# A change to a kernel

A Trainium2 kernel in raw Bass. Each change is traced through the code before it is run; then its result is given, and at the end why.

## The inputs

From the reference program:

~~~python
D_MODEL = 2048
BATCH = 1
SEQ = 512
DEPTH = 2
N_MIXERS = 4
MIX_WIDTH = D_MODEL
GROUP_WIDTH = MIX_WIDTH // N_MIXERS
HEAD_DIM = 128
N_HEADS = GROUP_WIDTH // HEAD_DIM
GLA_DK = HEAD_DIM // 2
GLA_DV = HEAD_DIM
GLA_RANK = 16
GLA_GATE_NORM = 16.0
GLA_CHUNK = 64
SWA_KV_HEADS = N_HEADS // 2
SWA_WINDOW = 128
DIFF_DQK = HEAD_DIM // 2
DIFF_BLOCK = 128
GDN_CONV = 4
GDN_CHUNK = 64
NORM_EPS = 1e-6
PROJ_SIZES = (
    N_HEADS * GLA_DK, N_HEADS * GLA_DK, N_HEADS * GLA_DV, GLA_RANK, GROUP_WIDTH,
    N_HEADS * HEAD_DIM, SWA_KV_HEADS * HEAD_DIM, SWA_KV_HEADS * HEAD_DIM, GROUP_WIDTH,
    N_HEADS * 2 * DIFF_DQK, N_HEADS * 2 * DIFF_DQK, N_HEADS * HEAD_DIM, GROUP_WIDTH,
    3 * GROUP_WIDTH, N_HEADS, N_HEADS, GROUP_WIDTH,
)
PROJ_WIDTH = 7192
kernel_name = "hybrid_parallel_heads_gla_swa_diff_gdn"
_drawn_inputs = setup_inputs
def setup_inputs(seed: int = 0) -> dict:
    key = jax.random.key(seed)
    ks = jax.random.split(key, 20)
    f32 = jnp.float32
    nrm = lambda k, shape: jax.random.normal(k, shape, f32)
    dt = jnp.exp(jax.random.uniform(ks[17], (DEPTH, N_HEADS), f32) * (math.log(0.1) - math.log(0.001)) + math.log(0.001))
    return {
        'x': nrm(ks[0], (BATCH, SEQ, D_MODEL)),
        'norm_g': 1.0 + 0.02 * nrm(ks[1], (DEPTH, D_MODEL)),
        'w_in': nrm(ks[2], (DEPTH, D_MODEL, PROJ_WIDTH)) * D_MODEL ** -0.5,
        'w_out': nrm(ks[3], (DEPTH, MIX_WIDTH, D_MODEL)) * MIX_WIDTH ** -0.5,
        'gla_w_lr2': nrm(ks[4], (DEPTH, GLA_RANK, N_HEADS * GLA_DK)) * GLA_RANK ** -0.5,
        'gla_b_lr2': 0.1 * nrm(ks[5], (DEPTH, N_HEADS * GLA_DK)),
        'gla_norm_g': 1.0 + 0.02 * nrm(ks[6], (DEPTH, GLA_DV)),
        'swa_q_norm_g': 1.0 + 0.02 * nrm(ks[7], (DEPTH, HEAD_DIM)),
        'swa_k_norm_g': 1.0 + 0.02 * nrm(ks[8], (DEPTH, HEAD_DIM)),
        'swa_sinks': nrm(ks[9], (DEPTH, N_HEADS)),
        'diff_q_norm_g': 1.0 + 0.02 * nrm(ks[10], (DEPTH, DIFF_DQK)),
        'diff_k_norm_g': 1.0 + 0.02 * nrm(ks[11], (DEPTH, DIFF_DQK)),
        'diff_lambda': 0.1 * nrm(ks[12], (DEPTH, 4, DIFF_DQK)),
        'diff_subln_g': 1.0 + 0.02 * nrm(ks[13], (DEPTH, HEAD_DIM)),
        'gdn_conv_w': nrm(ks[14], (DEPTH, GDN_CONV, 3 * GROUP_WIDTH)) * GDN_CONV ** -0.5,
        'gdn_A_log': jnp.log(jax.random.uniform(ks[15], (DEPTH, N_HEADS), f32, 1.0, 16.0)),
        'gdn_dt_bias': dt + jnp.log(-jnp.expm1(-dt)),
        'gdn_norm_g': 1.0 + 0.02 * nrm(ks[16], (DEPTH, HEAD_DIM)),
    }
def setup_inputs(seed=0):
    import zlib
    import numpy as np
    out = dict(_drawn_inputs(seed))
    spreads = {}
    factors = {'gla_b_lr2': 3.2,
     'gla_norm_g': 6.782,
     'swa_q_norm_g': 8.0,
     'swa_k_norm_g': 8.0,
     'diff_q_norm_g': 8.0,
     'diff_k_norm_g': 8.0,
     'diff_lambda': 4.35,
     'diff_subln_g': 8.0,
     'gdn_norm_g': 7.168,
     'swa_sinks': 64.0}
    for name, (base, spread) in spreads.items():
        noise = np.random.default_rng([zlib.crc32(name.encode()), seed]).standard_normal(out[name].shape)
        drawn = base * np.exp(spread * noise) if base else spread * noise
        out[name] = __import__('jax').numpy.asarray(drawn.astype(out[name].dtype))
    for name, factor in factors.items():
        out[name] = (out[name] * factor).astype(out[name].dtype)
    return out
~~~

## The kernel

This version passes the check below. Parts that the changes do not touch are left out, as marked.

~~~python
import math
from contextlib import ExitStack
import concourse.bass as bass
import numpy as np
from concourse import mybir
F32 = mybir.dt.float32
F32R = mybir.dt.float32r
U8 = mybir.dt.uint8
ALU = mybir.AluOpType
ACT = mybir.ActivationFunctionType
AX = mybir.AxisListType
P = 128
DEPTH, SEQ, D_MODEL = 2, 512, 2048
TILES = SEQ // P
# ... lines 15 to 38 left out
SLOT = dict(dq=4, dk=5, dv=8, dz=3, bz=4, az=5, aq=6, av=7, bq=8, bkv=9, cq=3, ck=11, cv=12, cz=5)
Y_TURNED = dict(dz=10, az=13)
FIRST_SLOT, SLOTS = 3, 11
GDN_STAGES = dict(dz=4, bz=10, az=10, aq=9, av=9)
CONV = dict(dq=10, dk=11, dv=12)
# ... lines 44 to 50 left out
BLK = 32
GAP = 9
class Steps:
    def __init__(self, sem, steps, before=0):
        self.sem, self.steps, self.before = sem, steps, before
# ... lines 56 to 58 left out
    def at(self, layer, step):
        return layer * len(self.steps) + (self.before + self.place[step])
    def before_layer(self, layer):
        return layer * len(self.steps) + self.before
    def one(self, step):
        assert self.steps[self.given % len(self.steps)] == step, (self.steps[self.given % len(self.steps)], step)
        self.given += 1
        return 1
def names(fmt, *ranges):
    out = [""]
    for r in ranges:
        out = [f"{a}{'.' if a else ''}{x}" for a in out for x in r]
    return [fmt + x for x in out] if fmt else out
T = range(TILES)
H = range(HEADS)
SUBST = range(BLK - 2, 0, -1)
TWOS = range(TILES // 2)
def gdn_pe():
# ... lines 77 to 83 stand in the diff
    return out
def gdn_act():
    out = []
    for u in TWOS:
        a, b = 2 * u, 2 * u + 1
        out += [f"{t}.{x}" for t in (a, b) for x in "sqk ex lnk rk irk".split()]
        out += [f"{t}.cut{i}" for t in (a, b) for i in range(P // BLK)] + ([f"{t}.gate" for t in T] if u == 0 else [])
        if u:
            out += [f"{a-1}.lno", f"{a-1}.ro"]
        out += [f"u{u}.y", f"u{u}.y7", f"u{u}.tt0", f"{a}.sqq", f"u{u}.tt2", f"{b}.sqq", f"{a}.sqo", f"{a}.lno", f"{a}.ro", f"{b}.sqo"]
# ... lines 94 to 106 stand in the diff
        out += [f"{a-1}.{x}" for x in y] if u else [f"{t}.g3" for t in T]
        out += [f"u{u}.xt", f"{b}.vn", f"u{u}.x", f"{a}.qn"]
        out += [f"u{u}.tt1", f"{b}.r", f"{b}.qn"] + ([f"{a}.{x}" for x in "rn0 rn1 rn2 rn qs".split()] if u else []) + [f"{a}.w"]
# ... lines 110 to 118 stand in the diff
QUADS = range(P // BLK)
GLA_DVE = ("g gh gl qd ki".split() + [f"qk{r}{c}" for r in QUADS for c in QUADS] +
           [f"d{j}{c}" for j in range(2) for c in QUADS] +
           "at0 at1 u0 s00 s01 u1 s10 s11 g3 redo y0 y1 y2 y3".split())
def swa_pe():
    out = []
    for t in T:
        out += ([f"{t-1}.pv"] if t else []) + [f"{t}.{x}" for x in "tr s0 s1 pt0 pt1".split()]
    return out + [f"{TILES-1}.pv"]
SWA_ACT = "gate qT kT p0 p1 p2 p3 es PT0".split()
SWA_DVE = "b0 b1 b2 b3 mx mxs nm es g3 den rd PT1 y0 y1 y2 y3".split()
TURNED = "q0 q1 k0 k1".split()
NORM_ACT = "bq bk cq ck lnb lnc rb rc".split()
NORM_DVE = "redb redc bq bk cq ck".split()
TWO_HEADS = 2
def dif_pe():
    out = []
    for t in reversed(T):
        if t < TWO_HEADS:
            out += [f"{t}.{x}" for x in "s0 s1 t0 v0 t1 v1".split()]
        else:
            out += [f"{t}.{x}" for x in "s0 s1 t0 v0 s2 t1 v1 s3 t2 v2 t3 v3".split()]
    return out
def dif_act():
    out = []
    for t in reversed(T):
        old = [f"{t+1}.lno", f"{t+1}.ro"] if t < TILES - 1 else []
        if t < TWO_HEADS:
            out += [f"{t}.{x}" for x in "gate p00 p01 p10 p11".split()] + old
            out += [f"{t}.{x}" for x in "p20 p21 p30 p31 wT0 wT1 sqo".split()]
        else:
            out += [f"{t}.{x}" for x in "gate p00 p01".split()] + old + [f"{t}.wT0"]
            out += [f"{t}.{x}" for h in H[1:] for x in (f"p{h}0", f"p{h}1", f"wT{h}")] + [f"{t}.sqo"]
    return out + ["0.lno", "0.ro"]
def dif_dve():
    out = []
    for t in reversed(T):
        redo, y = ([f"{t+1}.redo"], [f"{t+1}.y{h}" for h in H]) if t < TILES - 1 else ([], [])
        if t < TWO_HEADS:
            out += [f"{t}.{x}" for x in "b00 b01 b10 b11 m0".split()] + redo
            out += [f"{t}.{x}" for x in "b20 b21 b30 b31 m1 r0 c0 w0 w1".split()] + y
            out += [f"{t}.{x}" for x in "r1 c1 w2 w3 g3 os".split()]
        else:
            out += [f"{t}.{x}" for x in "b00 b01 m00 m01".split()] + redo
            out += [f"{t}.{x}" for x in "r0 c0 w0 b10 b11 m10 m11".split()] + y
            out += [f"{t}.{x}" for x in "r1 c1 w1".split()]
            out += [f"{t}.{x}" for h in H[2:] for x in (f"b{h}0", f"b{h}1", f"m{h}0", f"m{h}1", f"r{h}", f"c{h}", f"w{h}")]
            out += [f"{t}.g3", f"{t}.os"]
    return out + [f"0.{x}" for x in "redo y0 y1 y2 y3".split()]
def hybrid_trunk(nc, x, wstream, wsmall, pcol, prow, wlr, cf, masks, out, rows, hops):
    ctx = ExitStack()
    with ctx:
# ... lines 171 to 183 left out
        general = sb("general", [P, 2, GW])
# ... lines 185 to 196 left out
        decs = sb("decs", [P, 3, TILES, HEADS])
# ... lines 198 to 200 left out
        def slot(n):
            return slots[:, n - FIRST_SLOT]
# ... lines 203 to 211 left out
        ident = cf_sb[:, 0:128]
        upto, after, upto_all, after_all = (cf_sb[:, 128 * i:128 * i + 128] for i in range(1, 5))
# ... lines 214 to 224 left out
        def cols(ap, n=128, parts=P):
            return ap.unsqueeze(2).broadcast_to([parts, ap.shape[1], n])
# ... lines 227 to 229 left out
        mh = [m.rearrange("p (h c) -> p h c", h=HEADS) for m in mix]
        U = dict(S=unit(8, 0), W=unit(8, 1), R=(unit(8, 3), unit(7, 3)), QS=(unit(8, 2), gen[1]),
                 KE=(unit(9, 0), unit(9, 1)), QK=(unit(9, 2), unit(9, 3)), NT=(unit(7, 0), unit(7, 1)),
# ... lines 233 to 248 left out
        gs = [dict(ss=general[:, 0, 64 * i:64 * i + 8], lnk=general[:, 0, 64 * i + 8:64 * i + 12],
                   rk=general[:, 0, 64 * i + 12:64 * i + 16], irk=general[:, 0, 64 * i + 16:64 * i + 20],
                   nb=general[:, 0, 64 * i + 20:64 * i + 24], cq=general[:, 0, 64 * i + 24:64 * i + 28],
                   redo=general[:, 0, 64 * i + 28:64 * i + 32], mo=general[:, 0, 64 * i + 32:64 * i + 36])
# ... lines 253 to 272 left out
        ss, rs = stat[:, 0:16], stat[:, 16:32]
# ... lines 274 to 318 left out
        S_ACT = Steps(sem("setup_act"), ["lnr", "rrow", "half", "eb", "aab", "ea", "la", "A", "L", "LT", "decs"] +
# ... lines 320 to 323 left out
        CONV_DVE = Steps(sem("conv_dve"), [x for c in ("dq", "dk", "dv") for b in range(5)
                                           for x in ([f"{c}{b}{s}" for s in ("t2", "t1", "t0")] if b < 4 else []) +
                                           ([f"{c}{b-1}mul"] if b else [])])
        CONV_ACT = Steps(sem("conv_act"), [x for c in ("dq", "dk", "dv")
                                           for x in [f"{c}{b}t3" for b in range(4)] + [f"{c}{b}" for b in range(4)]])
        D_PE = Steps(sem("gdn_pe"), gdn_pe())
        D_ACT = Steps(sem("gdn_act"), gdn_act())
        D_DVE = Steps(sem("gdn_dve"), gdn_dve())
# ... lines 332 to 425 left out
        def _(pe):
# ... lines 427 to 432 left out
            def project(l, q, kt0, kts, act_kt, turned=False, ahead=None, mixer=None, stages=1, skip=0,
                        spread=1.0, last_of=True):
                slots_n, given = int(spread * 2 * (kts - skip)), 0
                for k in range(kts):
# ... lines 437 to 441 left out
                    for b in range(4):
                        if k == 0:
                            pe.wait_ge(acc_free, acc_free_value(l, q, b))
                        c = slice(b * P, b * P + P)
# ... lines 446 to 466 left out
            def gdn(l):
                q, k, v = (slot(CONV[c]) for c in ("dq", "dk", "dv"))
                def quarters():
                    for x in range(2):
                        for g in range(2):
                            for j in range(2):
                                for r in range(2):
                                    n = 2 * g + x
                                    yield (x, n, 2 * g + r, slice(CH * j, CH * j + CH), j, slice(CH * r, CH * r + CH), r,
                                           slice(CH * n, CH * n + CH))
                def done(step, last):
                    last.then_inc(D_PE.sem, D_PE.one(step))
                def dve_at(step):
# ... lines 480 to 489 stand in the diff
                    done(f"{t}.{step}", last)
                for u in TWOS:
                    a, b = 2 * u, 2 * u + 1
                    ka, qa, kb, qb = (s[:, :, t * P:t * P + P] for t in (a, b) for s in (k, q))
                    if u:
# ... lines 495 to 510 stand in the diff
                    products(b, 1, kb, qb, "kq")
                    yield
                    for _ in range(GAP):
                        yield
                    dve_at(f"u{u}.in{P // BLK - 1}")
                    plain()
                    for x, n, h, js, j, rs_, r, ns in quarters():
                        last = nc.tensor.matmul(y_out[rs_, j, ns], U["NT"][x][js, h, js], X2[js, n, r],
                                                start=True, stop=True)
                    done(f"u{u}.y", last)
                    for n in range(4):
                        last = nc.tensor.transpose(mh[1][:, n], X2[:, n].rearrange("p r c -> p (r c)"), ident)
                    done(f"u{u}.tx", last)
                    yield
                    act_at(f"u{u}.y")
                    dve_at(f"u{u}.xt")
                    plain()
                    for x, n, h, js, j, rs_, r, ns in quarters():
                        last = nc.tensor.matmul(p_out[js, r, ns], XT2[rs_, n, js], Y2[rs_, j, ns],
                                                start=True, stop=True)
                    done(f"u{u}.q", last)
                    yield
                    dve_at(f"u{u}.x")
                    plain()
                    for x in range(2):
                        for h in H:
                            n, r = 2 * (h // 2) + x, h % 2
                            for j in range(2):
                                js = slice(CH * j, CH * j + CH)
                                nc.tensor.matmul(end_fin[js, 4 * x + h], X2[js, n, r], ident[js, js],
# ... lines 541 to 543 left out
                    done(f"u{u}.fin", last)
                    if u:
                        products(a, 2, ka, U["S"], "ks")
                        products(a, 3, qa, U["S"], "qs")
                    yield
                    act_at(f"u{u}.y7")
                    dve_at(f"u{u}.tt1")
                    plain()
                    for x in range(2):
                        for h in H:
                            last = nc.tensor.matmul(end_pt[0:CH, 4 * x + h], Y7[:, 4 * x + h],
                                                    U["TT"][x][CH:P, h, CH:P], start=True, stop=True)
                    done(f"u{u}.pt", last)
                    yield
                    act_at(f"u{u}.tt2")
                    dve_at(f"{a}.rn" if u else f"{a}.r")
# ... lines 560 to 578 left out
            def gla(l, t):
# ... lines 580 to 582 left out
                else:
                    pe.wait_ge(D_DVE.sem, D_DVE.at(l, f"{TILES-1}.y3"))
# ... lines 585 to 700 left out
                        last = nc.tensor.transpose(mh[2][:, j], Z["S"][h % 2][0][:, P * j:P * j + P], ident)
# ... lines 702 to 774 left out
            def turn_y(l, k):
                src = slot(SLOT[("dz", "az", "bz", "cz")[k // 4]])
# ... lines 777 to 841 left out
        def _(act):
# ... lines 843 to 851 left out
            def rms(l, St, t, ln, r, src, dst, scale, ready):
                ready()
                nc.scalar.activation(dst, src, ACT.Ln, bias=eps_t[:, :], scale=scale).then_inc(St.sem, St.one(ln))
                act.wait_ge(St.sem, St.at(l, ln))
                nc.scalar.activation(dst, dst, ACT.Exp, scale=-0.5).then_inc(St.sem, St.one(r))
# ... lines 857 to 866 left out
            def x_square(l, k):
                if k >= 8 and k % 4 == 0:
                    act.wait_ge(X_DVE.sem, X_DVE.at(l, f"g{k//4-2}"))
                nc.scalar.activation(sq[:, k % 8], xT[:, k], ACT.Square).then_inc(X_ACT.sem, X_ACT.one(f"sq{k}"))
# ... lines 871 to 873 left out
            def x_scale(l):
                s = lambda step: (S_ACT.sem, S_ACT.one(step))
# ... lines 876 to 878 left out
                act.wait_ge(S_ACT.sem, S_ACT.at(l, "lnr"))
# ... lines 880 to 906 left out
            for l in range(DEPTH):
                act.dma_start(wlr_sb[:, :], wlr[l:l + 1].rearrange("a r n -> (a r) n")).then_inc(wlr_in, 16)
                x_scale(l)
                def conv_gate(c):
# ... lines 911 to 918 left out
                    for b in range(4):
                        act.wait_ge(CONV_DVE.sem, CONV_DVE.at(l, f"{c}{b}t0"))
                        if b >= 2:
                            act.wait_ge(CONV_DVE.sem, CONV_DVE.at(l, f"{c}{b-2}mul"))
                        nc.scalar.activation(general[:, b % 2], slot(CONV[c])[:, b], ACT.Tanh) \
# ... lines 924 to 929 left out
                nc.scalar.activation(xr_half[:, :], xr[:, :, 0], ACT.Copy, scale=0.5) \
                    .then_inc(S_ACT.sem, S_ACT.one("half"))
                nc.scalar.activation(beta[:, :, :], small[:, :, 0:HEADS], ACT.Exp, scale=-1.0) \
                    .then_inc(S_ACT.sem, S_ACT.one("eb"))
                act.wait_ge(S_DVE.sem, S_DVE.at(l, "av"))
                t16 = stat[:, 0:16].rearrange("p (t h) -> p t h", t=TILES)
                nc.scalar.activation(t16, small[:, :, HEADS:], ACT.Abs) \
                    .then_inc(S_ACT.sem, S_ACT.one("aab"))
                act.wait_ge(S_ACT.sem, S_ACT.at(l, "aab"))
                nc.scalar.activation(t16, t16, ACT.Exp, scale=-1.0).then_inc(S_ACT.sem, S_ACT.one("ea"))
                act.wait_ge(S_ACT.sem, S_ACT.at(l, "ea"))
                nc.scalar.activation(t16, t16, ACT.Ln, bias=1.0).then_inc(S_ACT.sem, S_ACT.one("la"))
                nc.scalar.activation(sa, prow_all[:, l, PR["alog"]:PR["alog"] + 4], ACT.Exp) \
                    .then_inc(S_ACT.sem, S_ACT.one("A"))
                conv_gate("dk")
                act.wait_ge(S_ACT.sem, S_ACT.at(l, "half"))
                act.wait_ge(S_PE.sem, S_PE.at(l, "dec"))
                nc.scalar.activation(glog[:, :, :].rearrange("p t h -> p (t h)"), mix[3][:, 0:16], ACT.Copy) \
                    .then_inc(S_ACT.sem, S_ACT.one("L"))
                turned_logs = slot(SLOT["bz"])[0:TILES * HEADS, 0, 0:P]
                nc.scalar.activation(turned_logs, mix[2][0:TILES * HEADS, 0:P], ACT.Copy) \
                    .then_inc(S_ACT.sem, S_ACT.one("LT"))
                nc.scalar.activation(decs[:, :, :, :].rearrange("p a t h -> p (a t h)"), mix[3][:, 0:48], ACT.Exp) \
                    .then_inc(S_ACT.sem, S_ACT.one("decs"))
                act.wait_ge(S_ACT.sem, S_ACT.at(l, "LT"))
# ... lines 955 to 959 left out
                def out_scale(t):
                    mo = gs[t % 2]["mo"]
                    act.wait_ge(D_DVE.sem, D_DVE.at(l, f"{t}.mo"))
                    nc.scalar.activation(mo, mo, ACT.Ln).then_inc(D_ACT.sem, D_ACT.one(f"{t}.lno"))
                    act.wait_ge(D_ACT.sem, D_ACT.at(l, f"{t}.lno"))
                    nc.scalar.activation(mo, mo, ACT.Exp, scale=-0.5).then_inc(D_ACT.sem, D_ACT.one(f"{t}.ro"))
                def gdn():
                    w = lambda st, step: act.wait_ge(st.sem, st.at(l, step))
# ... lines 968 to 975 stand in the diff
                        nc.scalar.activation(G["lnk"], G["ss"][:, 4:8], ACT.Ln, bias=eps_t[:, :]) \
                            .then_inc(*s(f"{t}.lnk"))
                        w(D_ACT, f"{t}.lnk")
                        nc.scalar.activation(G["rk"], G["lnk"], ACT.Exp, scale=-1.0).then_inc(*s(f"{t}.rk"))
                        nc.scalar.activation(G["irk"], G["lnk"], ACT.Exp, scale=0.5).then_inc(*s(f"{t}.irk"))
                    def q_squares(t):
                        w(D_DVE, f"{t}.qn")
                        nc.scalar.activation(U["QN"][t], U["QN"][t], ACT.Square).then_inc(*s(f"{t}.sqq"))
                    for u in TWOS:
                        a, b = 2 * u, 2 * u + 1
                        natural(a)
                        yield
                        natural(b)
                        yield
                        for t in (a, b):
                            x = t % 2
                            w(D_DVE, f"{t}.nt3")
                            for i in range(P // BLK):
                                r = slice(BLK * i, BLK * i + BLK)
# ... lines 995 to 1008 left out
                        w(D_PE, f"u{u}.y")
# ... lines 1010 to 1012 left out
                        w(D_PE, f"u{u}.fin")
# ... lines 1014 to 1017 left out
                        w(D_PE, f"u{u}.pt")
# ... lines 1019 to 1022 left out
                        w(D_DVE, f"{a}.o")
                        nc.scalar.activation(U["W"], U["QS"][0], ACT.Square).then_inc(*s(f"{a}.sqo"))
# ... lines 1025 to 1029 left out
                        nc.scalar.activation(U["W"], U["QS"][1], ACT.Square).then_inc(*s(f"{b}.sqo"))
                        yield
                delta = gdn()
                for c, n in GDN_STAGES.items():
                    for _ in range(n - 1):
                        next(delta)
                    if c == "bz":
                        act.wait_ge(D_DVE.sem, D_DVE.at(l, f"{TILES-1}.g3"))
                    if c == "aq":
                        act.wait_ge(D_DVE.sem, D_DVE.at(l, f"{TILES-1}.qk"))
# ... lines 1040 to 1047 left out
                for t in T:
                    w = lambda st, s, t=t: act.wait_ge(st.sem, st.at(l, f"{t}.{s}"))
                    s = lambda step, t=t: (A_ACT.sem, A_ACT.one(f"{t}.{step}"))
# ... lines 1051 to 1073 left out
                def y_hi(k):
                    if k < 12:
                        act.wait_ge(kt_done, kt_value(l, IN_KTS - KT + k))
                    if k < 2 * HEADS:
                        c = ("dz", "az")[k // HEADS]
                        act.wait_ge(Y_DVE.sem, Y_DVE.at(l, f"{c}{P//BLK-1}{P//BLK-1}"))
                        src = slot(Y_TURNED[c])[:, k % HEADS]
                    else:
                        act.wait_ge(S_PE.sem, S_PE.at(l, f"yT{k}"))
                        src = mix[k % 4][:, :]
                    nc.scalar.activation(actT_hi[:, k], src, ACT.Copy, scale=pcv(l, PC["y"] + k)) \
                        .then_inc(S_ACT.sem, S_ACT.one(f"yhi{k}"))
                def squares(t):
                    s = lambda step: (N_ACT.sem, N_ACT.one(f"{t}.{step}"))
                    if t:
                        act.wait_ge(N_DVE.sem, N_DVE.at(l, f"{t-1}.redc"))
                    nc.scalar.activation(W["SQ"][:, 0:4].rearrange("p g c -> p (g c)"), slot(SLOT["bq"])[:, t],
                                         ACT.Square).then_inc(*s("bq"))
                    nc.scalar.activation(W["SQ"][:, 4:6].rearrange("p g c -> p (g c)"),
                                         slot(SLOT["bkv"])[:, t, 0:256], ACT.Square).then_inc(*s("bk"))
                    for i, c in enumerate(("cq", "ck")):
                        nc.scalar.activation(general[:, i], slot(SLOT[c])[:, t], ACT.Square).then_inc(*s(c))
                def inverses(t):
                    each = (("b", ssb, rsb, HD), ("c", ss, rs, DK))
                    for c, src, dst, width in each:
                        act.wait_ge(N_DVE.sem, N_DVE.at(l, f"{t}.red{c}"))
# ... lines 1100 to 1122 left out
                for t in T:
                    w = lambda st, s, t=t: act.wait_ge(st.sem, st.at(l, f"{t}.{s}"))
                    s = lambda step, t=t: (B_ACT.sem, B_ACT.one(f"{t}.{step}"))
# ... lines 1126 to 1175 left out
                def dif_scale(t):
                    act.wait_ge(C_DVE.sem, C_DVE.at(l, f"{t}.redo"))
# ... lines 1178 to 1182 left out
                for t in back:
                    w = lambda st, s, t=t: act.wait_ge(st.sem, st.at(l, f"{t}.{s}"))
                    s = lambda step, t=t: (C_ACT.sem, C_ACT.one(f"{t}.{step}"))
# ... lines 1186 to 1210 left out
                    for h in H if t >= TWO_HEADS else ():
# ... lines 1212 to 1215 left out
                        nc.scalar.activation(Z["WT"][h % 2][:, 0:n], mh[2][:, 0:n], ACT.Copy).then_inc(*s(f"wT{h}"))
                    w(C_DVE, "os")
                    nc.scalar.activation(Z["SQO"], Z["OS"], ACT.Square).then_inc(*s("sqo"))
# ... lines 1219 to 1235 left out
        def _(dve):
# ... lines 1237 to 1281 left out
            def x_total(l, n):
                a = 4 * (n % 2)
                s = lambda step: (X_DVE.sem, X_DVE.one(f"{step}{n}"))
# ... lines 1285 to 1291 left out
            def gate(St, l, t, Zs, tmp):
                dve.wait_ge({id(D_DVE): D_ACT, id(A_DVE): A_ACT, id(B_DVE): B_ACT, id(C_DVE): C_ACT}[id(St)].sem,
# ... lines 1294 to 1307 left out
            for l in range(DEPTH):
                def sw(step):
                    dve.wait_ge(S_DVE.sem, S_DVE.at(l, step))
                def si(step):
                    return S_DVE.sem, S_DVE.one(step)
# ... lines 1313 to 1321 left out
                dve.wait_ge(S_ACT.sem, S_ACT.at(l, "rrow"))
# ... lines 1323 to 1327 left out
                for r in range(P // BLK):
                    rs_ = slice(BLK * r, BLK * r + BLK)
                    last = dve.transpose(xr[rs_], by_block(rrow)[rs_, :, r])
# ... lines 1331 to 1338 left out
                dve.reduce_sum(small[:, :, :], rows_of[:, :, :, RANK:RANK + 2 * HEADS].rearrange("p g t c -> p t c g"),
                               AX.X).then_inc(*si("ba"))
                def taps(c, b):
                    q = CHUNKS.index(c)
                    src, dst = slot(SLOT[c])[:, b], slot(CONV[c])[:, b]
# ... lines 1344 to 1346 left out
                    for i, prev in ((2, None), (1, "t2"), (0, "t1")):
                        if prev:
                            dve.wait_ge(CONV_DVE.sem, CONV_DVE.at(l, f"{c}{b}{prev}"))
                        d = 3 - i
                        dve.scalar_tensor_tensor(dst[:, d:], src[:, 0:SEQ - d], tap[i], dst[:, d:],
                                                 ALU.mult, ALU.add).then_inc(CONV_DVE.sem, CONV_DVE.one(f"{c}{b}t{i}"))
                def decayed(t):
                    for h in H:
                        dve.tensor_scalar(U["EX"][t % 2][:, h], unit(5, t)[:, h], glog[:, t, h:h + 1], 0.0,
                                          ALU.subtract, ALU.min).then_inc(D_DVE.sem, D_DVE.one(f"{t}.dx{h}"))
                def silu(c, b):
                    dst = slot(CONV[c])[:, b]
                    dve.wait_ge(CONV_ACT.sem, CONV_ACT.at(l, f"{c}{b}"))
                    dve.scalar_tensor_tensor(dst, general[:, b % 2], 1.0, dst, ALU.add, ALU.mult) \
                        .then_inc(CONV_DVE.sem, CONV_DVE.one(f"{c}{b}mul"))
                def conv(c):
                    for b in T:
                        taps(c, b)
# ... lines 1365 to 1370 stand in the diff
                if l == 0:
                    lambda_sums()
                dve.wait_ge(S_ACT.sem, S_ACT.at(l, "eb"))
                dve.tensor_scalar(beta[:, :, :], beta[:, :, :], 1.0, None, ALU.add).then_inc(*si("b1"))
                sw("b1")
                dve.reciprocal(beta[:, :, :], beta[:, :, :]).then_inc(*si("beta"))
                sw("beta")
                dve.tensor_scalar(nbeta[:, :, :], beta[:, :, :], -1.0, None, ALU.mult).then_inc(*si("nbeta"))
# ... lines 1379 to 1383 left out
                turned_out("dk")
                taps("dk", 0)
                dve.wait_ge(S_ACT.sem, S_ACT.at(l, "A"))
                t16 = stat[:, 0:16].rearrange("p (t h) -> p t h", t=TILES)
                dve.scalar_tensor_tensor(glog[:, :, :], av, 0.0, t16, ALU.max, ALU.add).then_inc(*si("sp"))
                sw("sp")
                dve.tensor_scalar(glog[:, :, :], glog[:, :, :], -1.0, None, ALU.mult).then_inc(*si("glog"))
                sw("glog")
                dve.tensor_tensor(glog[:, :, :], glog[:, :, :], sa.unsqueeze(1).broadcast_to([P, TILES, HEADS]),
                                  ALU.mult).then_inc(*si("gA"))
                for b in range(1, TILES):
                    taps("dk", b)
                    silu("dk", b - 1)
# ... lines 1397 to 1402 stand in the diff
                conv("dv")
                dve.memset(two_tt, 0.0).then_inc(*si("zero_tt"))
# ... lines 1405 to 1412 stand in the diff
                    dve.reduce_sum(G["redo"], U["W"], AX.X).then_inc(*gi(f"{t}.redo"))
                    gw(D_DVE, f"{t}.redo")
                    dve.scalar_tensor_tensor(G["mo"], G["redo"], 1.0 / HD, G["cq"], ALU.mult, ALU.add) \
                        .then_inc(*gi(f"{t}.mo"))
                def gdn_out(t):
                    gz = slot(SLOT["dz"])[:, t].rearrange("p (h c) -> p h c", h=HEADS)
                    gw(D_ACT, f"{t}.ro")
                    gw(D_DVE, f"{t}.g3")
                    for h in H:
                        dve.scalar_tensor_tensor(gz[:, h], U["QS"][t % 2][:, h], gs[t % 2]["mo"][:, h:h + 1], gz[:, h],
                                                 ALU.mult, ALU.mult).then_inc(*gi(f"{t}.y{h}"))
# ... lines 1424 to 1439 stand in the diff
                    dve.reduce_sum(G["ss"][:, 0:4], U["QN"][t], AX.X).then_inc(*gi(f"{t}.redq"))
                    gw(D_DVE, f"{t}.redq")
                    dve.tensor_scalar(G["cq"], G["ss"][:, 0:4], EPS, EPS * HD, ALU.add, ALU.mult) \
                        .then_inc(*gi(f"{t}.cq"))
                def gates_of(t):
                    G, x = gs[t % 2], t % 2
                    gw(D_ACT, f"{t}.irk")
                    dve.tensor_tensor(G["nb"], nbeta[:, t], G["rk"], ALU.mult).then_inc(*gi(f"{t}.nb"))
                    dve.tensor_tensor(U["EI"][x], U["EX"][x], heads(upto_all), ALU.mult).then_inc(*gi(f"{t}.ei"))
                def gram(t):
                    G, x = gs[t % 2], t % 2
                    gw(D_DVE, f"{t}.nb")
                    gw(D_PE, f"{t}.kk")
                    for h in H:
                        dve.scalar_tensor_tensor(U["NT"][x][:, h], mh[2 + x][:, h], G["nb"][:, h:h + 1],
                                                 U["EX"][x][:, h], ALU.mult, ALU.mult).then_inc(*gi(f"{t}.nt{h}"))
                def masked(t):
                    gw(D_PE, f"{t}.kq")
                    gw(D_DVE, f"{t}.ei")
                    dve.tensor_tensor(U["QK"][t % 2], mh[t % 2], U["EI"][t % 2], ALU.mult).then_inc(*gi(f"{t}.qk"))
                def values_of(t):
                    R = U["R"][t % 2]
                    gw(D_DVE, f"{t}.vn")
                    dve.scalar_tensor_tensor(R, R, 1.0 if t else -1.0, cols(gs[t % 2]["irk"]),
                                             ALU.mult, ALU.mult).then_inc(*gi(f"{t}.r"))
                def old_state(t):
                    R = U["R"][t % 2]
                    gw(D_PE, f"{t}.ks")
                    gw(D_DVE, f"{t}.r")
                    for h in H:
                        dve.scalar_tensor_tensor(R[:, h], mh[2][:, h], decs[:, 0, t, h:h + 1], R[:, h],
                                                 ALU.mult, ALU.subtract).then_inc(*gi(f"{t}.{('rn0', 'rn1', 'rn2', 'rn')[h]}"))
                    gw(D_PE, f"{t}.qs")
                    dve.tensor_tensor(U["QS"][t % 2], mh[3], cols(decs[:, 0, t]), ALU.mult).then_inc(*gi(f"{t}.qs"))
                def new_values(t):
                    gw(D_PE, f"{t}.tr")
                    dve.tensor_tensor(U["W"], mh[0], cols(gs[t % 2]["nb"]), ALU.mult).then_inc(*gi(f"{t}.w"))
                def new_state(t):
                    gw(D_PE, f"{t}.s")
                    if t:
                        for h in H:
                            dve.scalar_tensor_tensor(U["S"][:, h], U["S"][:, h], decs[:, 2, t, h:h + 1], mh[1][:, h],
                                                     ALU.mult, ALU.add).then_inc(*gi(f"{t}.{('s0', 's1', 's2', 's')[h]}"))
                    else:
                        dve.tensor_copy(U["S"], mh[1]).then_inc(*gi(f"{t}.s"))
                def outputs(t):
                    gw(D_PE, f"{t}.o")
                    if t:
                        gw(D_DVE, f"{t}.qs")
                        dve.tensor_tensor(U["QS"][t % 2], mh[0], U["QS"][t % 2], ALU.add).then_inc(*gi(f"{t}.o"))
                    else:
                        dve.tensor_copy(U["QS"][0], mh[0]).then_inc(*gi(f"{t}.o"))
                def block_inverse(u):
                    gw(D_ACT, f"{2*u+1}.cut{P // BLK - 1}")
                    dve.tensor_tensor(N_blk, N_blk, after_blk.unsqueeze(1).broadcast_to([P, 8, BLK]), ALU.mult) \
                        .then_inc(*gi(f"u{u}.up"))
                    gw(D_DVE, f"u{u}.up")
                    dve.tensor_tensor(Y_blk, N_blk, diag_blk.unsqueeze(1).broadcast_to([P, 8, BLK]), ALU.add) \
                        .then_inc(*gi(f"u{u}.first"))
                    done = "first"
                    for i in SUBST:
                        n = BLK - 1 - i
                        gw(D_DVE, f"u{u}.{done}")
                        nc.vector.stream_shuffle(row_blk[:, :, 0:n], Y_blk[:, :, i + 1:], [i] * BLK) \
                            .then_inc(*gi(f"u{u}.row{i}"))
                        gw(D_DVE, f"u{u}.row{i}")
                        dve.tensor_tensor(part_blk[:, :, 0:n], row_blk[:, :, 0:n],
                                          N_blk[:, :, i:i + 1].broadcast_to([P, 8, n]), ALU.mult) \
                            .then_inc(*gi(f"u{u}.part{i}"))
                        gw(D_DVE, f"u{u}.part{i}")
                        dve.tensor_tensor(Y_blk[:, :, i + 1:], part_blk[:, :, 0:n], Y_blk[:, :, i + 1:], ALU.add) \
                            .then_inc(*gi(f"u{u}.sum{i}"))
                        done = f"sum{i}"
                    gw(D_DVE, f"u{u}.{done}")
# ... lines 1514 to 1519 stand in the diff
                    gates_of(a)
                    if u:
                        gdn_mean(a - 1)
                    sums_of(b)
                    dve.memset(X2_cols, 0.0).then_inc(*gi(f"u{u}.xi"))
                    gates_of(b)
                    gram(a)
                    gram(b)
# ... lines 1528 to 1534 stand in the diff
                        gdn_out(a - 1)
                    else:
                        for t in T:
                            gate(D_DVE, l, t, slot(SLOT["dz"])[:, t], slot(SLOT["bz"])[:, t])
                    gw(D_PE, f"u{u}.tx")
                    dve.tensor_copy(XT2, mh[1]).then_inc(*gi(f"u{u}.xt"))
                    turned_tile("dv", b, U["R"][1], "vn")
                    gw(D_PE, f"u{u}.q")
                    plain()
                    dve.copy_predicated(X2_by_r, m_x[LEVELS - 1][:, 0:CH].unsqueeze(1).unsqueeze(1)
                                        .broadcast_to([P, 2, 4, CH]),
                                        p_out.rearrange("p r (n c) -> p r n c", n=4)).then_inc(*gi(f"u{u}.x"))
                    turned_tile("dq", a, U["QN"][a], "qn")
                    gw(D_PE, f"u{u}.fin")
                    dve.tensor_copy(two_tt[CH:P, :, CH:P], end_fin[CH:P]).then_inc(*gi(f"u{u}.tt1"))
                    values_of(b)
                    turned_tile("dq", b, U["QN"][b], "qn")
                    if u:
                        old_state(a)
                    new_values(a)
                    new_state(a)
                    outputs(a)
                    if u + 1 < len(TWOS):
                        decayed(a + 2)
                    q_sums(a)
# ... lines 1560 to 1565 stand in the diff
                        new_state(b)
# ... lines 1567 to 1572 stand in the diff
                dve.memset(V["S"][:, 0], 0.0).then_inc(A_DVE.sem, A_DVE.one("zero_s"))
                dve.memset(V["AT"], 0.0).then_inc(A_DVE.sem, A_DVE.one("zero_a"))
                dve.tensor_copy(V["UPTO"], upto).then_inc(A_DVE.sem, A_DVE.one("upto"))
                def turn_blocks(c, rows):
                    src = slot(SLOT[c]).rearrange("p t (h c) -> p t h c", h=HEADS)
                    dst = slot(Y_TURNED[c]).rearrange("p h (t c) -> p t h c", t=TILES)
                    for r in rows:
                        rs_ = slice(BLK * r, BLK * r + BLK)
                        for f in range(P // BLK):
                            fs = slice(BLK * f, BLK * f + BLK)
                            dve.transpose(dst[fs, :, :, rs_], src[rs_, :, :, fs]) \
                                .then_inc(Y_DVE.sem, Y_DVE.one(f"{c}{r}{f}"))
                for t in T:
                    w = lambda st, s, t=t: dve.wait_ge(st.sem, st.at(l, f"{t}.{s}"))
                    s = lambda step, t=t: (A_DVE.sem, A_DVE.one(f"{t}.{step}"))
                    q, k = slot(SLOT["aq"])[:, t, 0:256], slot(SLOT["aq"])[:, t, 256:512]
                    w(A_ACT, "l")
                    dve.scalar_tensor_tensor(V["G"], mix[1][:, 0:256], 0.0, V["T0"], ALU.min, ALU.subtract) \
                        .then_inc(*s("g"))
                    w(A_DVE, "g")
                    dve.tensor_copy(V["GH"], V["G"]).then_inc(*s("gh"))
                    w(A_DVE, "gh")
                    dve.tensor_tensor(V["GL"], V["G"], V["GH"].bitcast(F32), ALU.subtract).then_inc(*s("gl"))
# ... lines 1596 to 1603 left out
                    for r in QUADS:
                        for c in QUADS:
                            rows, cs = slice(BLK * r, BLK * r + BLK), slice(BLK * c, BLK * c + BLK)
                            dve.transpose(turned[cs, :, rows], both[rows, :, cs]).then_inc(*s(f"qk{r}{c}"))
                    grown = V["EB"].rearrange("p (q c) -> p q c", q=2)
                    for j in range(2):
                        for c in QUADS:
                            rows, cs = slice(CH * j + BLK, CH * j + CH), slice(BLK * c, BLK * c + BLK)
# ... lines 1612 to 1615 left out
                    for i in range(2):
                        plain()
                        dve.copy_predicated(V["AT"][:, i::2], heads(m_upto)[:, 0:2], mh[3 - i][:, i::2]) \
# ... lines 1619 to 1621 left out
                    for j in range(2):
# ... lines 1623 to 1625 left out
                        dve.tensor_tensor(new, mh[j][:, 0:2], old, ALU.add).then_inc(*s(f"u{j}"))
# ... lines 1627 to 1635 left out
                    dve.reduce_sum(ss[:, 0:4], V["SQO"], AX.X).then_inc(*s("redo"))
# ... lines 1637 to 1641 left out
                def y_lo(k):
                    src = slot(Y_TURNED[("dz", "az")[k // HEADS]])[:, k % HEADS] if k < 2 * HEADS else mix[k % 4][:, :]
                    dve.wait_ge(S_ACT.sem, S_ACT.at(l, f"yhi{k}"))
# ... lines 1645 to 1647 left out
                def sums(t):
                    s = lambda step: (N_DVE.sem, N_DVE.one(f"{t}.{step}"))
                    dve.wait_ge(N_ACT.sem, N_ACT.at(l, f"{t}.bk"))
                    dve.reduce_sum(ssb, W["SQ"], AX.X).then_inc(*s("redb"))
                    dve.wait_ge(N_ACT.sem, N_ACT.at(l, f"{t}.ck"))
                    dve.reduce_sum(ss, RQ, AX.X).then_inc(*s("redc"))
                def normalise(t):
                    s = lambda step: (N_DVE.sem, N_DVE.one(f"{t}.{step}"))
# ... lines 1656 to 1658 left out
                    dve.tensor_tensor(q, q, cols(rsb[:, 0:4]), ALU.mult).then_inc(*s("bq"))
                    dve.tensor_tensor(k, k, cols(rsb[:, 4:6]), ALU.mult).then_inc(*s("bk"))
                    dve.wait_ge(N_ACT.sem, N_ACT.at(l, f"{t}.rc"))
                    for i, c in enumerate("qk"):
                        v = slot(SLOT["c" + c])[:, t].rearrange("p (g c) -> p g c", c=DK)
                        dve.tensor_tensor(v, v, cols(rs[:, 8 * i:8 * i + 8], n=DK), ALU.mult).then_inc(*s("c" + c))
# ... lines 1665 to 1679 left out
                for t in T:
                    w = lambda st, s, t=t: dve.wait_ge(st.sem, st.at(l, f"{t}.{s}"))
                    s = lambda step, t=t: (B_DVE.sem, B_DVE.one(f"{t}.{step}"))
# ... lines 1683 to 1690 left out
                    dve.reduce_max(sa, W["SB"][:, :, 0:n], AX.X).then_inc(*s("mx"))
# ... lines 1692 to 1729 left out
                def dif_sum(t):
                    dve.wait_ge(C_ACT.sem, C_ACT.at(l, f"{t}.sqo"))
                    dve.reduce_sum(ss[:, 0:4], Z["SQO"], AX.X).then_inc(C_DVE.sem, C_DVE.one(f"{t}.redo"))
# ... lines 1733 to 1739 left out
                for t in back:
                    w = lambda st, s, t=t: dve.wait_ge(st.sem, st.at(l, f"{t}.{s}"))
                    s = lambda step, t=t: (C_DVE.sem, C_DVE.one(f"{t}.{step}"))
# ... lines 1743 to 1748 left out
                                dve.scalar_tensor_tensor(Z["S"][g][m][:, 256 * i:256 * i + n],
                                                         dist[:, 384 - P * t:384 - P * t + n], -SLOPES_C[h],
                                                         mix[m][:, 256 * i:256 * i + n], ALU.mult, ALU.add) \
# ... lines 1752 to 1766 left out
                            dve.scalar_tensor_tensor(Z["S"][g][0][:, c], Z["S"][g][1][:, c], stat[:, 24 + h:25 + h],
                                                     Z["S"][g][0][:, c], ALU.mult, ALU.add).then_inc(*s(f"w{h}"))
# ... lines 1769 to 1805 left out
                    dve.tensor_tensor(Z["OS"], mh[3], cols(stat[:, 16:24:2]), ALU.mult).then_inc(*s("os"))
# ... lines 1807 to 1839 left out
def kernel(**inputs):
# ... lines 1841 to 1843 left out
    L = DEPTH
# ... lines 1845 to 1892 left out
~~~

## The check

Each version is built for the chip and then run in the instruction-level simulator with its race detector on. The run must end, and the outputs must be finite and agree with the reference within bounds. A version can fail by a data race, a semaphore race, a deadlock, NaN or inf, wrong values, a read of memory that it has not written, or a refusal by the build. The simulator fills memory that was never written with NaN and refuses most reads of bytes that still belong to an earlier tile. The race detector takes semaphore waits and drains, with what follows from them, as order. Queue order serves between TensorE's matmuls and transposes, except in the row-tile case below; on another engine it does not order a compute instruction's write after an earlier compute instruction's read, whatever the distance. It also counts as data races, when nothing orders them, two engines on one PSUM bank and 32-partition quadrant, reads included; two matmuls from different row tiles of one tiling mode into one bank and quadrant; and two Pool instructions in which different Q7 cores both read or both write the same 16 partitions, the cores being counted from each operand's start partition. A wait on an engine's compute instruction covers its earlier compute instructions. Most reads of SBUF or PSUM bytes last written under another tensor's name are refused, padding included.

## Change 1, to the kernel above

~~~diff
--- before.py
+++ after.py
@@ -77,7 +77,7 @@
     out = []
     for u in TWOS:
         a, b = 2 * u, 2 * u + 1
-        out += [f"{a}.nat", f"{b}.nat", f"{a}.kk", f"{b}.kk", f"{a}.kq", f"{b}.kq"]
+        out += [f"{a}.kk", f"{b}.kk", f"{a}.kq", f"{b}.kq"]
         out += [f"u{u}.{x}" for x in ("y", "tx", "q", "fin")]
         out += ([f"{a}.ks", f"{a}.qs"] if u else []) + [f"u{u}.pt", f"{a}.tr", f"{a}.s", f"{a}.o", f"{b}.ks", f"{b}.qs"]
         out += [f"{b}.tr"] + ([f"{b}.s"] if b < TILES - 1 else []) + [f"{b}.o"]
@@ -94,13 +94,13 @@
     return out + [f"{TILES-1}.lno", f"{TILES-1}.ro"]
 def gdn_dve():
     y = "y0 y1 y2 y3".split()
-    out = [f"{t}.dx{h}" for t in (0, 1) for h in H]
+    out = ["0.kn", "1.kn"] + [f"{t}.dx{h}" for t in (0, 1) for h in H]
     for u in TWOS:
         a, b = 2 * u, 2 * u + 1
-        out += [f"{a}.{x}" for x in "ke red nb ei".split()]
+        out += [f"{a}.{x}" for x in "red ke nb ei".split()]
         if u:
             out += [f"{a-1}.redo", f"{a-1}.mo"]
-        out += ([f"{b}.ke"] if b < TILES - 1 else []) + [f"{b}.red", f"u{u}.xi", f"{b}.nb", f"{b}.ei"]
+        out += [f"{b}.red"] + ([f"{b}.ke"] if b < TILES - 1 else []) + [f"u{u}.xi", f"{b}.nb", f"{b}.ei"]
         out += [f"{t}.nt{h}" for t in (a, b) for h in H] + [f"{a}.qk", f"{b}.qk", f"u{u}.up", f"u{u}.first"]
         out += [f"u{u}.{x}{i}" for i in SUBST for x in ("row", "part", "sum")]
         out += [f"u{u}.in{i}" for i in range(P // BLK)] + [f"{a}.vn", f"{a}.r"]
@@ -110,9 +110,9 @@
         out += ([f"{a}.s{h}" for h in range(3)] if u else []) + [f"{a}.s", f"{a}.o"]
         out += [f"{a+2}.dx{h}" for h in H] if u + 1 < len(TWOS) else []
         out += [f"{t}.{x}" for t in (a, b) for x in ("redq", "cq")]
-        out += [f"{b}.{x}" for x in "rn0 rn1 rn2 rn qs".split()] + [f"{a}.redo", f"{a}.mo", f"{b}.w"]
+        out += [f"{b}.{x}" for x in "rn0 rn1 rn2 rn qs".split()] + [f"{a}.redo", f"{a}.mo"] + ([f"{a+2}.kn"] if u + 1 < len(TWOS) else []) + [f"{b}.w"]
         out += [f"{a}.{x}" for x in y] + ([f"{b}.s{x}" for x in ("0", "1", "2", "")] if b < TILES - 1 else [])
-        out += [f"{b}.o"] + ([f"{b+2}.dx{h}" for h in H] if u + 1 < len(TWOS) else [])
+        out += [f"{b}.o"] + ([f"{b+2}.dx{h}" for h in H] + [f"{b+2}.kn"] if u + 1 < len(TWOS) else [])
     return out + [f"{TILES-1}.{x}" for x in ["redo", "mo"] + y]
 GLA_PE = "u cum a us o".split()
 GLA_ACT = "abs e l eb enb gate sqo0 sqo1 lno ro".split()
@@ -480,10 +480,6 @@
                     pe.wait_ge(D_DVE.sem, D_DVE.at(l, step))
                 def act_at(step):
                     pe.wait_ge(D_ACT.sem, D_ACT.at(l, step))
-                def natural(t):
-                    for h in H:
-                        last = nc.tensor.transpose(mh[1][:, h], k[:, h, t * P:t * P + P], ident)
-                    done(f"{t}.nat", last)
                 def products(t, bank, lhsT, rhs, step):
                     for h in H:
                         last = nc.tensor.matmul(mh[bank][:, h], lhsT[:, h], rhs[:, h], start=True, stop=True)
@@ -495,16 +491,9 @@
                         dve_at(f"{a-1}.o")
                     else:
                         pe.wait_ge(S_ACT.sem, S_ACT.at(l, "decs"))
-                        pe.wait_ge(CONV_DVE.sem, CONV_DVE.at(l, "dv3mul"))
-                    natural(a)
+                        pe.wait_ge(CONV_DVE.sem, CONV_DVE.at(l, "dk3mul"))
                     yield
-                    act_at(f"{a}.sqk")
-                    dve_at(f"{a}.ke")
-                    natural(b)
                     yield
-                    act_at(f"{b}.sqk")
-                    if b < TILES - 1:
-                        dve_at(f"{b}.ke")
                     products(a, 2, ka, ka, "kk")
                     products(b, 3, kb, kb, "kk")
                     products(a, 0, ka, qa, "kq")
@@ -968,8 +957,8 @@
                     s = lambda step: (D_ACT.sem, D_ACT.one(step))
                     def natural(t):
                         G = gs[t % 2]
-                        w(D_PE, f"{t}.nat")
-                        nc.scalar.activation(U["SQ"][:, 4:8], mh[1], ACT.Square).then_inc(*s(f"{t}.sqk"))
+                        w(D_DVE, f"{t}.kn")
+                        nc.scalar.activation(U["SQ"][:, 4:8], U["KE"][t % 2], ACT.Square).then_inc(*s(f"{t}.sqk"))
                         w(D_DVE, f"{t}.dx3")
                         nc.scalar.activation(U["EX"][t % 2], U["EX"][t % 2], ACT.Exp).then_inc(*s(f"{t}.ex"))
                         w(D_DVE, f"{t}.red")
@@ -1365,6 +1354,15 @@
                         if b:
                             silu(c, b - 1)
                     silu(c, TILES - 1)
+                gw = lambda st, step: dve.wait_ge(st.sem, st.at(l, step))
+                gi = lambda step: (D_DVE.sem, D_DVE.one(step))
+                def turned_tile(c, t, dst, step):
+                    src = slot(CONV[c])[:, :, t * P:t * P + P].rearrange("p h (r c) -> p h r c", c=BLK)
+                    for r in range(P // BLK):
+                        for f in range(P // BLK):
+                            rs_, fs = slice(BLK * r, BLK * r + BLK), slice(BLK * f, BLK * f + BLK)
+                            last = dve.transpose(dst[rs_, :, fs], src[fs, :, r])
+                    last.then_inc(*gi(f"{t}.{step}"))
                 if l == 0:
                     dve.wait_ge(taps_halved, 1)
                 conv("dq")
@@ -1397,6 +1395,9 @@
                 silu("dk", TILES - 1)
                 if l:
                     dve.wait_ge(xout, l * (16 * TILES) + 1)
+                gw(CONV_DVE, "dk3mul")
+                for t in range(2):
+                    turned_tile("dk", t, U["KE"][t], "kn")
                 dve.wait_ge(S_DVE.sem, S_DVE.at(l, "gA"))
                 turned_out("dv")
                 dve.wait_ge(masks_done, 2)
@@ -1405,8 +1406,6 @@
                 dve.wait_ge(rows_in, 16 * (l + 1))
                 for t in range(2):
                     decayed(t)
-                gw = lambda st, step: dve.wait_ge(st.sem, st.at(l, step))
-                gi = lambda step: (D_DVE.sem, D_DVE.one(step))
                 def gdn_mean(t):
                     G = gs[t % 2]
                     gw(D_ACT, f"{t}.sqo")
@@ -1424,16 +1423,11 @@
                 def sums_of(t):
                     G, x = gs[t % 2], t % 2
                     gw(D_ACT, f"{t}.sqk")
+                    dve.reduce_sum(G["ss"][:, 4:8], U["SQ"][:, 4:8], AX.X).then_inc(*gi(f"{t}.red"))
                     if t < TILES - 1:
-                        dve.tensor_tensor(U["KE"][x], mh[1], cols(decs[:, 1, t]), ALU.mult).then_inc(*gi(f"{t}.ke"))
-                    dve.reduce_sum(G["ss"][:, 4:8], U["SQ"][:, 4:8], AX.X).then_inc(*gi(f"{t}.red"))
-                def turned_tile(c, t, dst, step):
-                    src = slot(CONV[c])[:, :, t * P:t * P + P].rearrange("p h (r c) -> p h r c", c=BLK)
-                    for r in range(P // BLK):
-                        for f in range(P // BLK):
-                            rs_, fs = slice(BLK * r, BLK * r + BLK), slice(BLK * f, BLK * f + BLK)
-                            last = dve.transpose(dst[rs_, :, fs], src[fs, :, r])
-                    last.then_inc(*gi(f"{t}.{step}"))
+                        gw(S_ACT, "decs")
+                        dve.tensor_tensor(U["KE"][x], U["KE"][x], cols(decs[:, 1, t]), ALU.mult) \
+                            .then_inc(*gi(f"{t}.ke"))
                 def q_sums(t):
                     G = gs[t % 2]
                     gw(D_ACT, f"{t}.sqq")
@@ -1514,6 +1508,7 @@
                     for i in range(P // BLK):
                         r, c = slice(BLK * i, BLK * i + BLK), BLK * i % CH
                         dve.transpose(X2_cols[r, :, c:c + BLK], Y_blk[r]).then_inc(*gi(f"u{u}.in{i}"))
+                gw(CONV_DVE, "dv3mul")
                 for u in TWOS:
                     a, b = 2 * u, 2 * u + 1
                     sums_of(a)
@@ -1528,7 +1523,6 @@
                     masked(a)
                     masked(b)
                     block_inverse(u)
-                    gw(CONV_DVE, "dv3mul")
                     turned_tile("dv", a, U["R"][0], "vn")
                     values_of(a)
                     if u:
@@ -1560,6 +1554,8 @@
                     q_sums(b)
                     old_state(b)
                     gdn_mean(a)
+                    if u + 1 < len(TWOS):
+                        turned_tile("dk", a + 2, U["KE"][0], "kn")
                     new_values(b)
                     gdn_out(a)
                     if b < TILES - 1:
@@ -1567,6 +1563,7 @@
                     outputs(b)
                     if u + 1 < len(TWOS):
                         decayed(b + 2)
+                        turned_tile("dk", b + 2, U["KE"][1], "kn")
                 gdn_mean(TILES - 1)
                 gdn_out(TILES - 1)
                 dve.wait_ge(D_DVE.sem, D_DVE.at(l, f"{TILES-1}.y3"))
~~~

### Trace

1. The diff, in order.
 - `gdn_pe`: drops `a.nat` and `b.nat`.
 - `gdn_dve`: adds `0.kn 1.kn` at the front, puts `red` before `ke`, adds `{a+2}.kn` before `b.w` and `{b+2}.kn` after `dx`.
 - PE: drops `natural` (bank 1) and its waits; `dv3mul` becomes `dk3mul`.
 - ACT: `sqk` waits `kn` and reads `U["KE"][t % 2]` instead of `mh[1]`.
 - DVE: `gw`, `gi` and `turned_tile` are defined earlier, and two `kn` tiles are turned after `dk3mul`.
 - `sums_of`: reduces first, then scales KE in place after `decs`.
 - The `dv3mul` wait moves ahead of the u loop, and two later `kn` calls are added.

2. Are the step lists still in issue order (`one` asserts it)? The DVE code for a layer gives 0.kn, 1.kn, 0.dx0..3, 1.dx0..3, then u=0: 0.red, 0.ke, 0.nb, 0.ei, 1.red, 1.ke, u0.xi, 1.nb, 1.ei. The list says the same. At the end of u=0 the code gives 1.rn0..rn, 1.qs, 0.redo, 0.mo, 2.kn, 1.w, 0.y0..y3, 1.s0..s, 1.o, 3.dx0..3, 3.kn. The list matches. At u=1: 2.red, 2.ke, 2.nb, 2.ei, 1.redo, 1.mo, 3.red (no 3.ke), u1.xi. It matches, and no kn follows since u+1 is 2. PE now begins 0.kk 1.kk 0.kq 1.kq, the order of the four products. Counts close for both layers, because `at` uses the list length.

3. Is the new turn right in shape and legal? `dst[rs_, :, fs]` is [32, 4, 32] and `src[fs, :, r]` is [32, 4, 32]: partitions are head channels, the columns are tokens 32r.. of tile t. Block (f, r) lands at token rows r, channel columns f, for each head. Over 16 blocks that is the transpose which `nc.tensor.transpose` made into bank 1. The Trainium skill's VectorE page says the DVE transposes only 32×32 blocks, which is why all sixteen are needed, and all sixteen are issued. Both ends are SBUF.

4. Who writes the source before 0.kn? Slot 11, heads 0..3, by `dk0mul`..`dk3mul`; `gw(CONV_DVE, "dk3mul")` stands directly before, and covers the earlier ones. Tiles 2 and 3 read the same slot after that. Nothing printed rewrites slot 11 before PE's own later reads of `k` in the same phase.

5. Does ACT read KE before it is complete? `w(D_DVE, "t.kn")` is the increment on the last of the sixteen; a wait covers earlier DVE instructions. Closed. Does `ke` overwrite KE while ACT squares it? `gw(D_ACT, "t.sqk")` is first in `sums_of`, and sqk itself waited kn, so both the WAR and the same-engine RAW are ordered. `decs` now has its own `gw(S_ACT, "decs")`, though the sqk wait already covers it, since ACT issues decs before sqk. ACT issues decs before gdn, and decs depends on `gA`-side DVE work issued before conv dv, so no cycle appears.

6. Can 2.kn overwrite KE[0] while PE still reads it for 0.s? `new_state(0)` waits `D_PE 0.s`, long before `gdn_mean(0)` and 2.kn. For KE[1], `new_state(1)` waits `D_PE 1.s` ahead of 3.kn. For tile 3, KE[1] is only squared, and `3.red` waits 3.sqk. Next layer's 0.kn and 1.kn come after `3.y3` of the layer before.

7. Does PE still see the scaled KE for `t.s`? The removed `dve_at(ke)` waits stood before kk. The state matmul is in left-out lines, but it comes after steps such as `a.rn`/`a.r`, which the printed `dve_at(f"{a}.rn" if u else f"{a}.r")` waits for. DVE issues 0.r after 0.ke, and 2.rn after 2.ke. For b, 1.rn and 1.w follow 1.ke likewise; the exact wait for b is not printed, but U["R"] and U["W"] consumers must wait on later steps than ke.

8. Is a PSUM bank still in use when kk and kq start? At u=0: banks 2 and 3 were last read by ACT for LT, L and decs; PE waits `decs`. Banks 0 and 1 in layer 1 were last read by smT on DVE (before dk3mul) and lnr on ACT (before decs). At u=1: PE waits `1.o`, which follows 1.s (bank 1), 1.rn (bank 2) and 1.qs (bank 3), and reads bank 0 itself. ACT's y, y7 and tt reads come before that by PE's own waits. Bank 1 no longer holds nat, so kq of b needs no sqk wait. The Trainium skill's PSUM page makes any two engines on one bank and quadrant a collision; these waits separate them.

9. PE used to wait dv3mul; what else rode on it? q is slot 10, and conv("dq") precedes dk3mul on DVE, so both operands of kk and kq are finished. ACT's sqk used to inherit dv3mul too: it writes SQ, whose place is not printed. The ACT `dv3` tanh waits `dv3t0`; the position of conv_gate("dv") is left out, but GDN needs it earlier on ACT. Then only `dv3mul` can be pending, touching general[:, 1] and slot 12. General's first half holds the gs statistics that are live beside SQ.

10. The gs statistics sit in `general[:, 0]`, which dv2mul reads as tanh data. 0.red writes `G["ss"]` there. Formerly nat supplied dv3mul; now `gw(CONV_DVE, "dv3mul")` before `for u in TWOS` closes it. ACT's lnk waits red, so it is covered as well. R[0] = unit(8,3) is also written after that wait.

11. SQ reuse: does 1.sqk overwrite SQ[4:8] before 0.red reads it? ACT's natural(0) waits `0.red` before lnk, and natural(1) follows. At u=1, ACT reaches natural(2) only after 1.sqo, which waited `1.o`; 1.red was far earlier.

12. KE = unit(9,0), unit(9,1) is now written earlier, before `masks_done` and conv("dv"). Does anything use slot 9 then? Printed dv work uses slots 8 and 12 and general; turned_logs is slot 4, rows slot 5. In layer 1 the `xout` wait still stands ahead of kn. The slot's older SWA readers are all behind that layer's output. Whether mask staging lies in slot 9 is left out, so no fault can be rested on it. The longer life of KE[0] from 0.mo to 2.red crosses only 1.w, 0.y, 1.s, 1.o and dx writes, in units other than 9.0 as far as printed.

13. Deadlock: DVE issues kn without waiting on ACT's gdn; ACT's ex waits dx3, issued after conv dv; conv dv waits conv ACT work, which precedes gdn. 2.kn and 3.kn wait nothing new.

14. Weighing: no printed line gives a failure. The riskiest new access is the early and in-place writing of KE, closed by `gw(D_ACT, sqk)`, by `D_PE t.s` and, for the statistics beside it, by the moved dv3mul wait. Residual risk is a race through an unprinted alias of slot 9 or SQ. The forecast is a pass.

Verdict before the run: it passes the check (chance of passing: 80 in 100).

### Result

The version passed the check. It also gave the right result on a Trainium2 chip.

## Why change 1 passed

A near version failed with a data race:

~~~text
RaceCondition: Single-core race (core 0)
WRITE(general) without proper synchronization with prior op READ(general) which is DVE instruction #160, but this WRITE is only synchronized with DVE instructions through #159.
Prior Instruction I-14032 : DVE TensorScalarPtr wait:S[conv_act]>=23 out=[dt.float32@slots_set+19456:[[22528, 128], [1, 512]]] in=[dt.float32@general_set:[[1024, 128], [1, 512]], 1, dt.float32@slots_set+19456:[[22528, 128], [1, 512]]] op0=AluOpType.add reverse0=False op1=AluOpType.mult reverse1=False apply_transpose=False is_tensor_scalar_addr=False is_scalar_tensor_tensor=True is_tensor_tensor_scan=False negate_second_output=False  update:S[conv_dve]++1
[cut]
~~~

From that version to this one:

~~~diff
--- before.py
+++ after.py
@@ -1394,9 +1394,9 @@
                     silu("dk", b - 1)
                 silu("dk", TILES - 1)
+                if l:
+                    dve.wait_ge(xout, l * (16 * TILES) + 1)
                 gw(CONV_DVE, "dk3mul")
                 for t in range(2):
                     turned_tile("dk", t, U["KE"][t], "kn")
-                if l:
-                    dve.wait_ge(xout, l * (16 * TILES) + 1)
                 dve.wait_ge(S_DVE.sem, S_DVE.at(l, "gA"))
                 turned_out("dv")
@@ -1509,4 +1509,5 @@
                         r, c = slice(BLK * i, BLK * i + BLK), BLK * i % CH
                         dve.transpose(X2_cols[r, :, c:c + BLK], Y_blk[r]).then_inc(*gi(f"u{u}.in{i}"))
+                gw(CONV_DVE, "dv3mul")
                 for u in TWOS:
                     a, b = 2 * u, 2 * u + 1
@@ -1523,5 +1524,4 @@
                     masked(b)
                     block_inverse(u)
-                    gw(CONV_DVE, "dv3mul")
                     turned_tile("dv", a, U["R"][0], "vn")
                     values_of(a)
~~~

Removing `natural` on PE removed the chain dv3mul, PE `nat`, ACT `sqk`, DVE `red`. The gs statistics lie in `general[:, 0]`, the half that `silu("dv", 2)` reads as tanh data. On DVE, queue order does not put a write behind an earlier read; that rule is the check's. `gw(CONV_DVE, "dv3mul")` before `for u in TWOS` restores the order, because a wait on an engine's compute instruction covers its earlier compute instructions.

The near version had that wait only after `block_inverse(u)`. Its message shows a read of `general` at offset 0, slots offset 19456 = 9 × 2048 + 1024, so slot 12 and b = 2. `conv_act>=23` is 16 + 4 + 3, the step dv2. The read is therefore `dv2mul`, #160. `conv` issues `taps(c, 3)` just before `silu(c, 2)`, so #159 is likely `dv3t0`, on which ACT's dv3 tanh waits before it goes on. The message does not name the write. It is likely the `reduce_sum` into `G["ss"][:, 4:8]` of `0.red`, the first gs write. Before the change, PE's dv3mul wait protected it.

The trace in hindsight. Step 10 decided it: it named the statistics in `general[:, 0]`, the `dv2mul` read and the moved wait. Two details are false. Step 9, "only `dv3mul` can be pending": the near run shows `dv2mul` unordered as well. Step 12, "crosses only 1.w, 0.y, 1.s, 1.o and dx": `3.kn` is also issued before `2.red`, though it writes unit(9,1). Step 7 (the wait for b), step 9 (where SQ lies and where `conv_gate("dv")` stands), step 11 (the wait before `1.sqo`) and step 12 (slot 9) rested on left-out lines. The pass settles these doubts for the simulator, and the chip run gave the right result.

To carry over. When a producer on another engine is removed, list every buffer its waits protected, including scratch that shares bytes with an earlier phase, and find a printed wait ahead of the first DVE write into each.
